# A change to a kernel

A Trainium2 kernel in Tile. Each change is traced through the code before it is run; then its result is given, and at the end why.

## The inputs

From the reference program:

~~~python
D_MODEL = 1024
BATCH = 1
SEQ = 512
DEPTH = 1
DEC_BATCH = 1
DEC_SEQ = 256
PAST_LEN = 128
DA_HEADS = 4
DA_HEAD_DIM = 64
DA_V_DIM = 2 * DA_HEAD_DIM
DA_WIDTH = DA_HEADS * DA_V_DIM
Q_BLOCK = 128
T5_BUCKETS = 32
T5_MAX_DIST = 128
GRID_W = 64
NA_HEADS = 8
NA_HEAD_DIM = 64
NA_WIDTH = NA_HEADS * NA_HEAD_DIM
NA_ROWS_MAX = 8
NA_COLS = 16
SPLIT_SIZES = (
    DA_HEADS * 2 * DA_HEAD_DIM,
    DA_HEADS * 2 * DA_HEAD_DIM,
    DA_WIDTH,
    DA_WIDTH,
    NA_WIDTH,
    NA_WIDTH,
    NA_WIDTH,
    NA_WIDTH,
    2 * D_MODEL,
)
IN_WIDTH = 4 * DA_WIDTH + 4 * NA_WIDTH + 2 * D_MODEL
NORM_EPS = 1e-6
SUBLN_EPS = 1e-5
kernel_name = "gated_diffattn_natten_encoder"
_drawn_inputs = setup_inputs
def setup_inputs(seed: int = 0) -> dict:
    key = jax.random.key(seed)
    ks = jax.random.split(key, 15)
    def nrm(k, shape, scale):
        return jax.random.normal(k, shape, jnp.float32) * scale
    return {
        "x_prompt": nrm(ks[0], (BATCH, SEQ, D_MODEL), 1.0),
        "x_sample": nrm(ks[1], (DEC_BATCH, DEC_SEQ, D_MODEL), 1.0),
        "t5_rel_bias": nrm(ks[2], (T5_BUCKETS, DA_HEADS), 0.5),
        "pre_norm_w": 1.0 + nrm(ks[3], (DEPTH, D_MODEL), 0.05),
        "post_norm_w": 1.0 + nrm(ks[4], (DEPTH, D_MODEL), 0.05),
        "w_in": nrm(ks[5], (DEPTH, D_MODEL, IN_WIDTH), D_MODEL ** -0.5),
        "lambda_q1": nrm(ks[6], (DEPTH, DA_HEAD_DIM), 0.1),
        "lambda_k1": nrm(ks[7], (DEPTH, DA_HEAD_DIM), 0.1),
        "lambda_q2": nrm(ks[8], (DEPTH, DA_HEAD_DIM), 0.1),
        "lambda_k2": nrm(ks[9], (DEPTH, DA_HEAD_DIM), 0.1),
        "subln_w": 1.0 + nrm(ks[10], (DEPTH, DA_V_DIM), 0.05),
        "na_rpb": nrm(ks[11], (DEPTH, NA_HEADS, 2 * NA_ROWS_MAX - 1, 2 * NA_COLS - 1), 0.5),
        "w_o_diff": nrm(ks[12], (DEPTH, DA_WIDTH, D_MODEL), DA_WIDTH ** -0.5),
        "w_o_na": nrm(ks[13], (DEPTH, NA_WIDTH, D_MODEL), NA_WIDTH ** -0.5),
        "w_out": nrm(ks[14], (DEPTH, D_MODEL, D_MODEL), D_MODEL ** -0.5),
    }
def setup_inputs(seed=0):
    import zlib
    import numpy as np
    out = dict(_drawn_inputs(seed))
    spreads = {}
    factors = {'lambda_q1': 3.009, 'lambda_k2': 8.0}
    for name, (base, spread) in spreads.items():
        noise = np.random.default_rng([zlib.crc32(name.encode()), seed]).standard_normal(out[name].shape)
        drawn = base * np.exp(spread * noise) if base else spread * noise
        out[name] = jnp.asarray(drawn.astype(out[name].dtype))
    for name, factor in factors.items():
        out[name] = (out[name] * factor).astype(out[name].dtype)
    return out
~~~

## The kernel

This version passes the check below.

~~~python
from contextlib import ExitStack
import numpy as np
import concourse.bass as bass
import concourse.tile as tile
from concourse import mybir
from concourse.bass_utils import run_bass_kernel_spmd
from concourse.masks import make_identity
F32 = mybir.dt.float32
F32R = mybir.dt.float32r
AF = mybir.ActivationFunctionType
ALU = mybir.AluOpType
P = 128
D = 1024
KT = 8
NP, NS = 512, 256
NT = NP + NS
TT = NT // P
MASKED = -1.0e30
def _bucket(rel):
    n = abs(rel)
    b = n if n < 8 else 8 + sum(n >= s for s in (12, 16, 23, 32, 46, 64, 91))
    return b + (16 if rel > 0 else 0)
def _onehot():
    oh = np.zeros((32, 1024), np.float32)
    for j in range(1023):
        oh[_bucket(511 - j), j] = 1.0
    return oh
def _masks():
    m = np.full((P, 4, 256), MASKED, np.float32)
    p = np.arange(P)[:, None]
    k = np.arange(256)[None, :]
    ci, cj = p // 8, k // 8
    m[:, 0][(cj >= ci) & (cj < ci + 16)] = 0.0
    m[:, 1][(p // 64) == (k // 128)] = 0.0
    for t in range(2):
        start = np.clip(32 * t + p // 4 - 8, 0, 48)
        cj = k // 4
        m[:, 2 + t][(cj >= start) & (cj < start + 16)] = 0.0
    return m
def _ap(t, off, dims):
    return bass.AP(tensor=t.tensor, offset=t.offset + off, ap=[t.ap[0]] + dims)
def encoder(ctx, tc, xT, x_p, x_s, wv, wt, wo, wout, pre_w, post_w, subln, t5, onehot,
            rpb, masks, lams, y_p, y_s):
    nc = tc.nc
    def mm(*a, **k):
        return tc.keep_in_program_order(nc.tensor.matmul(*a, **k))
    def transpose(*a):
        return tc.keep_in_program_order(nc.tensor.transpose(*a))
    def pool(name, stack=ctx, side="left", **kw):
        return stack.enter_context(tc.tile_pool(name=name, side=side, **kw))
    const = pool("const", bufs=1)
    wpool = pool("wpool", bufs=2)
    hT_ctx = ctx.enter_context(ExitStack())
    hpool = pool("hpool", hT_ctx, bufs=1)
    vB_ctx = ctx.enter_context(ExitStack())
    vBpool = pool("vBpool", vB_ctx, bufs=1)
    vA_ctx = ctx.enter_context(ExitStack())
    vApool = pool("vApool", vA_ctx, bufs=1)
    dps = pool("dps", bufs=2, space=bass.MemoryType.PSUM)
    sps = pool("sps", bufs=2, space=bass.MemoryType.PSUM)
    tps = pool("tps", bufs=2, space=bass.MemoryType.PSUM)
    def dense_tile(nm):
        return dps.tile([P, 1024], F32, tag="d", name=nm)
    def sc_tile(nm):
        return sps.tile([P, 512], F32, tag="s", name=nm)
    def tp_tile(nm):
        return tps.tile([P, 512], F32, tag="t", name=nm)
    prew = const.tile([P, KT], F32, name="prew")
    nc.sync.dma_start(prew, pre_w)
    ident = const.tile([P, P], F32, name="ident")
    make_identity(nc, ident)
    mhalf = const.tile([P, TT], F32, name="mhalf")
    nc.vector.memset(mhalf, -0.5)
    def load_raw(src, nm):
        raw = wpool.tile([P, 1024], F32, tag="raw", name=nm)
        nc.sync.dma_start(raw, src)
        return raw
    def split(raw, nm, dst=None):
        hi = (dst or wpool).tile([P, 1024], F32R, tag="hi", bufs=2, name=nm + "h")
        lo = (dst or wpool).tile([P, 1024], F32R, tag="lo", bufs=2, name=nm + "l")
        nc.scalar.copy(hi, raw)
        nc.vector.tensor_tensor(lo, raw, hi.bitcast(F32), ALU.subtract)
        return hi, lo
    def load_w(src, nm, dst=None):
        return split(load_raw(src, nm), nm, dst)
    def project(whi, wlo, rhs, kts, nm):
        ps = dense_tile(nm)
        for n, (kw, kr) in enumerate(kts):
            a, z = n == 0, n == len(kts) - 1
            wh = whi[:, kw * P:(kw + 1) * P]
            wl = wlo[:, kw * P:(kw + 1) * P]
            rh, rl = rhs[kr]
            for w_, r_, s, e in ((wh, rh, a, False), (wh, rl, False, False), (wl, rh, False, z)):
                mm(ps[:, 0:NP], w_, r_[:, 0:NP], start=s, stop=e)
                mm(ps[:, NP:NT], w_, r_[:, NP:NT], start=s, stop=e)
            yield 0.98
        return ps
    def split_to(hi, lo, src):
        nc.scalar.copy(hi, src)
        nc.vector.tensor_tensor(lo, src, hi.bitcast(F32), ALU.subtract)
    def tok_rows(xp, xs, j):
        if j < 4:
            return bass.AP(tensor=xp.tensor, offset=xp.offset + 16 * j * D,
                           ap=[[D, 16], [64 * D, 8], [1, D]])
        return bass.AP(tensor=xs.tensor, offset=xs.offset + 32 * (j - 4) * D,
                       ap=[[D, 32], [64 * D, 4], [1, D]])
    st = ctx.enter_context(ExitStack())
    spool = pool("start", st, side="right", bufs=1)
    xk = [spool.tile([P, NT], F32, name=f"x{k}") for k in range(KT)]
    raws = []
    for k in range(KT):
        nc.sync.dma_start(xk[k], xT[:, k])
        if k % 2 == 0 and k < 4:
            raws.append(load_raw(wv[k // 2], f"wv{k // 2}"))
    vA = [vApool.tile([P, 512], F32, name=f"vA{j}") for j in range(TT)]
    vB = [vBpool.tile([P, 512], F32, name=f"vB{j}") for j in range(TT)]
    ssq = spool.tile([P, TT], F32, name="ssq")
    junk = spool.tile([P, D], F32, name="junk")
    rstd = const.tile([P, TT], F32, name="rstd")
    xp_hl = []
    def xprep(k):
        hi = hpool.tile([P, NT], F32R, tag=f"h{k}", name=f"xh{k}")
        lo = hpool.tile([P, NT], F32R, tag=f"l{k}", name=f"xl{k}")
        nc.scalar.activation(hi, xk[k], AF.Copy, scale=prew[:, k:k + 1])
        nc.vector.scalar_tensor_tensor(lo, xk[k], prew[:, k:k + 1], hi.bitcast(F32),
                                       ALU.mult, ALU.subtract)
        xp_hl.append((hi, lo))
    def v_psum(nm):
        a = [dense_tile(f"{nm}d{i}") for i in range(2)]
        b = [sc_tile(f"{nm}s{i}") for i in range(2)]
        return [a[0][:, 0:512], a[0][:, 512:1024], a[1][:, 0:512], a[1][:, 512:1024], b[0], b[1]]
    def v_mms(out, k, hl, whi, wlo, first, last):
        s = (k % 2) * 512
        xh, xl = hl
        for j in range(TT):
            t = slice(j * P, (j + 1) * P)
            mm(out[j], xh[:, t], whi[:, s:s + 512], start=first, stop=False)
            mm(out[j], xh[:, t], wlo[:, s:s + 512], start=False, stop=False)
            mm(out[j], xl[:, t], whi[:, s:s + 512], start=False, stop=last)
    va_ps = v_psum("va")
    w = None
    for k in range(KT):
        xprep(k)
        if k % 2 == 0:
            i = k // 2
            w = split(raws[i] if i < len(raws) else load_raw(wv[i], f"wv{i}"), f"wv{i}")
        v_mms(va_ps, k, xp_hl[k], w[0], w[1], k == 0, k == KT - 1)
    for j in range(TT):
        xn = spool.tile([P, D], F32, tag="xn", bufs=2, name=f"xn{j}")
        nc.sync.dma_start(xn, tok_rows(x_p, x_s, j))
        nc.scalar.activation(junk, xn, AF.Square, accum_out=ssq[:, j:j + 1])
    ms = spool.tile([P, TT], F32, name="ms")
    nc.vector.tensor_scalar(ms, ssq, 1.0 / D, 1e-6, ALU.mult, ALU.add)
    nc.gpsimd.tensor_tensor(rstd, ms, mhalf, ALU.pow)
    ones = spool.tile([P, P], F32, name="ones")
    nc.vector.memset(ones, 1.0)
    diag = spool.tile([P, TT, P], F32, name="diag")
    rb = spool.tile([P, NT], F32, name="rb")
    rp = [tp_tile("rp0"), tp_tile("rp1")]
    for j in range(TT):
        nc.vector.tensor_scalar(diag[:, j], ident, rstd[:, j:j + 1], None, ALU.mult)
        mm(rp[j // 4][:, (j % 4) * P:(j % 4 + 1) * P], ones, diag[:, j], start=True, stop=True)
    nc.vector.tensor_copy(rb[:, 0:NP], rp[0])
    nc.vector.tensor_copy(rb[:, NP:NT], rp[1][:, 0:NS])
    for j in range(TT):
        nc.scalar.activation(vA[j], va_ps[j], AF.Copy, scale=rstd[:, j:j + 1])
    hT = []
    for k in range(KT):
        hf = spool.tile([P, NT], F32, tag="hf", bufs=2, name=f"hf{k}")
        nc.vector.scalar_tensor_tensor(hf, xk[k], prew[:, k:k + 1], rb, ALU.mult, ALU.mult)
        hi = hpool.tile([P, NT], F32R, tag=f"h{k}", name=f"hh{k}")
        lo = hpool.tile([P, NT], F32R, tag=f"l{k}", name=f"hl{k}")
        split_to(hi, lo, hf)
        hT.append((hi, lo))
    vb_ps = v_psum("vb")
    for k in range(KT):
        if k % 2 == 0:
            w = load_w(wv[4 + k // 2], f"wv{4 + k // 2}")
        v_mms(vb_ps, k, hT[k], w[0], w[1], k == 0, k == KT - 1)
    for j in range(TT):
        nc.scalar.copy(vB[j], vb_ps[j])
    dpool = pool("dram", bufs=1, space=bass.MemoryType.DRAM)
    t5s = const.tile([32, 4], F32, name="t5s")
    nc.sync.dma_start(t5s, t5)
    sub8 = const.tile([P, 1], F32, name="sub8")
    nc.sync.dma_start(sub8, subln)
    nc.vector.tensor_scalar(sub8, sub8, 0.8, None, ALU.mult)
    msk = const.tile([P, 4, 256], F32, name="msk")
    nc.sync.dma_start(msk, masks)
    ohs = spool.tile([32, 512], F32, tag="oh", bufs=2, name="ohs0")
    ohs2 = spool.tile([32, 512], F32, tag="oh", bufs=2, name="ohs1")
    nc.sync.dma_start(ohs, onehot[:, 0:512])
    nc.sync.dma_start(ohs2, onehot[:, 512:1024])
    g_dram = dpool.tile([4, 1024], F32, name="g_dram")
    for i, o_ in enumerate((ohs, ohs2)):
        gp = tp_tile(f"gp{i}")
        mm(gp[0:4, :], t5s, o_, start=True, stop=True)
        gs = spool.tile([4, 512], F32, tag="gs", bufs=1, name=f"gs{i}")
        nc.vector.tensor_copy(gs, gp[0:4, :])
        nc.sync.dma_start(g_dram[:, i * 512:(i + 1) * 512], gs)
    lv = spool.tile([P, 4, 64], F32, name="lv")
    nc.sync.dma_start(lv, bass.AP(tensor=lams.tensor, offset=lams.offset,
                                  ap=[[0, P], [64, 4], [1, 64]]))
    lsum = const.tile([P, 2], F32, name="lsum")
    for i in range(2):
        nc.vector.tensor_tensor(lv[:, 2 * i], lv[:, 2 * i], lv[:, 2 * i + 1], ALU.mult)
        nc.vector.tensor_reduce(lsum[:, i:i + 1], lv[:, 2 * i], mybir.AxisListType.X, ALU.add)
    nc.scalar.activation(lsum, lsum, AF.Exp)
    nlam = const.tile([P, 1], F32, name="nlam")
    nc.vector.tensor_tensor(nlam, lsum[:, 1:2], lsum[:, 0:1], ALU.subtract)
    nc.vector.tensor_scalar(nlam, nlam, 0.2, None, ALU.subtract)
    st.close()
    upool = pool("upool", side="right", bufs=1)
    zpool = pool("zpool", side="right", bufs=4)
    com = ctx.enter_context(ExitStack())
    stk = pool("stk", com, side="right", bufs=8)
    ppool = pool("ppool", com, side="right", bufs=5)
    ptpool = pool("ptpool", com, side="right", bufs=2)
    small = pool("small", com, side="right", bufs=4)
    aS = ctx.enter_context(ExitStack())
    apool = pool("apool", aS, side="right", bufs=1)
    u = [(upool.tile([P, NT], F32R, name=f"uh{k}"), upool.tile([P, NT], F32R, name=f"ul{k}"))
         for k in range(KT)]
    lo_half, hi_half = slice(0, 64), slice(64, P)
    def stack_tiles(nm):
        return stk.tile([P, NT], F32R, tag="stk", name=nm)
    def make_q(ps, nm):
        out = []
        for m, (own, oth) in enumerate(((lo_half, hi_half), (hi_half, lo_half))):
            t = stack_tiles(f"{nm}{m}")
            nc.scalar.activation(t[own], ps[own, 0:NT], AF.Copy, scale=0.125)
            nc.vector.scalar_tensor_tensor(t[oth], ps[own, 0:NT], 0.125, t[own].bitcast(F32),
                                           ALU.mult, ALU.subtract)
            out.append(t)
        return out
    def make_k(ps, nm):
        out = []
        for m, (own, oth) in enumerate(((lo_half, hi_half), (hi_half, lo_half))):
            th, tl = stack_tiles(f"{nm}h{m}"), stack_tiles(f"{nm}l{m}")
            nc.scalar.copy(th[own], ps[own, 0:NT])
            nc.vector.tensor_tensor(tl[own], ps[own, 0:NT], th[own].bitcast(F32), ALU.subtract)
            nc.vector.tensor_copy(th[oth], th[own].bitcast(F32))
            nc.vector.tensor_copy(tl[oth], tl[own].bitcast(F32))
            out.append((th, tl))
        return out
    all_k = [(k, k) for k in range(KT)]
    def proj_w(i, nm):
        whi, wlo = load_w(wt[i], nm)
        return (yield from project(whi, wlo, hT, all_k, nm + "p"))
    def make_z(i, nm):
        ps = yield from proj_w(i, nm)
        z = zpool.tile([P, NT], F32, tag="z", name=nm + "z")
        nc.scalar.activation(z, ps[:, 0:NT], AF.Silu)
        return z
    def a_bias(h):
        bp = apool.tile([P, 560], F32, tag="bp", bufs=2, name=f"bp{h}")
        bs = apool.tile([P, 288], F32, tag="bs", bufs=1, name=f"bs{h}")
        nc.sync.dma_start(bp, bass.AP(tensor=g_dram.tensor, offset=g_dram.offset + h * 1024,
                                      ap=[[1, 16], [64, 8], [1, 560]]))
        nc.sync.dma_start(bs, bass.AP(tensor=g_dram.tensor, offset=g_dram.offset + h * 1024 + 256,
                                      ap=[[1, 32], [64, 4], [1, 288]]))
        return bp, bs
    def a_group(h, t0, nq, rows, gi):
        nk = nq * P
        x = {}
        key = ("A", h, t0)
        def scores(i):
            nm = f"{h}_{t0}_{i}"
            q0 = t0 + i * P
            qs, ks = val["q", h], val["k", h]
            bias = val["bias", h][gi]
            if i == 0:
                x["linv"] = small.tile([P, 4, 2], F32, tag="linv", name=f"linv{h}_{t0}")
                x["ss"] = small.tile([P, 4], F32, tag="ss", name=f"ss{h}_{t0}")
            linv = x["linv"]
            pm = []
            st_ = small.tile([P, 4], F32, tag="st", name=f"st{nm}")
            sc2 = None
            for m in range(2):
                if nk == 512:
                    sc = sc_tile(f"sc{nm}{m}")
                else:
                    sc2 = sc2 if sc2 is not None else sc_tile(f"sc{nm}")
                    sc = sc2[:, m * nk:(m + 1) * nk]
                mm(sc, qs[m][:, q0:q0 + P], ks[m][0][:, t0:t0 + nk], start=True, stop=False)
                mm(sc, qs[m][:, q0:q0 + P], ks[m][1][:, t0:t0 + nk], start=False, stop=True)
                p = ppool.tile([P, 512], F32, tag="p", name=f"p{nm}{m}")
                b = _ap(bias, (64 * rows - 1) + (P // rows) * i, [[-1, 64], [-64, rows]])
                nc.vector.tensor_tensor_reduce(
                    out=p[:, 0:nk].rearrange("p (c r) -> p c r", r=rows),
                    in0=sc.rearrange("p (c r) -> p c r", r=rows), in1=b, scale=-1.0,
                    scalar=3.0e38, op0=ALU.add, op1=ALU.min, accum_out=st_[:, m:m + 1])
                nc.scalar.activation(p[:, 0:nk], p[:, 0:nk], AF.Exp, bias=st_[:, m:m + 1],
                                     scale=-1.0, accum_out=st_[:, 2 + m:3 + m])
                pm.append(p)
            nc.vector.reciprocal(linv[:, i], st_[:, 2:4])
            cf = small.tile([P, 1], F32, tag="cf", name=f"cf{nm}")
            nc.vector.tensor_scalar(cf, linv[:, i, 1:2], st_[:, 2:3], nlam, ALU.mult, ALU.mult)
            nc.vector.scalar_tensor_tensor(pm[0][:, 0:nk], pm[1][:, 0:nk], cf, pm[0][:, 0:nk],
                                           ALU.mult, ALU.add)
            x["p", i] = pm[0]
            return 4 * nk / 2400
        def turn(i):
            nm = f"{h}_{t0}_{i}"
            pt = tp_tile(f"pt{nm}")
            for k in range(nq):
                transpose(pt[:, k * P:(k + 1) * P], x["p", i][:, k * P:(k + 1) * P], ident)
            pT = ptpool.tile([P, 512], F32, tag="pT", name=f"pT{nm}")
            nc.scalar.copy(pT[:, 0:nk], pt[:, 0:nk])
            x["t", i] = pT
            return nq * 0.109
        def pv(i):
            nm = f"{h}_{t0}_{i}"
            if i == 0:
                x["o"] = tp_tile(f"o{h}_{t0}")
            o = x["o"][:, i * P:(i + 1) * P]
            for k in range(nq):
                mm(o, x["t", i][:, k * P:(k + 1) * P], vA[t0 // P + k][:, h * P:(h + 1) * P],
                   start=k == 0, stop=k == nq - 1)
            jk = ppool.tile([P, P], F32, tag="jk", bufs=1, name=f"jk{nm}")
            nc.scalar.activation(jk, o, AF.Square, scale=x["linv"][:, i, 0:1],
                                 accum_out=x["ss"][:, i:i + 1])
            if i == nq - 1:
                norm()
            return nq * 0.218
        def norm():
            nm = f"{h}_{t0}"
            fr = small.tile([P, 4], F32, tag="fr", name=f"fr{nm}")
            nc.vector.tensor_scalar(fr[:, 0:nq], x["ss"][:, 0:nq], 1.0 / 128.0, 1e-5,
                                    ALU.mult, ALU.add)
            nc.gpsimd.tensor_tensor(fr[:, 0:nq], fr[:, 0:nq], mhalf[:, 0:nq], ALU.pow)
            nc.vector.tensor_tensor(fr[:, 0:nq], fr[:, 0:nq], x["linv"][:, 0:nq, 0], ALU.mult)
            on = ppool.tile([P, 512], F32, tag="p", name=f"on{nm}")
            for i in range(nq):
                nc.vector.tensor_scalar(on[:, i * P:(i + 1) * P], x["o"][:, i * P:(i + 1) * P],
                                        fr[:, i:i + 1], None, ALU.mult)
            x["on"] = on
        def out():
            nm = f"{h}_{t0}"
            ot = tp_tile(f"ot{nm}")
            for i in range(nq):
                transpose(ot[:, i * P:(i + 1) * P], x["on"][:, i * P:(i + 1) * P], ident)
            uf = ppool.tile([P, 512], F32, tag="p", name=f"uf{nm}")
            nc.vector.scalar_tensor_tensor(uf[:, 0:nk], ot[:, 0:nk], sub8,
                                           val["z", h][:, t0:t0 + nk], ALU.mult, ALU.mult)
            split_to(u[h][0][:, t0:t0 + nk], u[h][1][:, t0:t0 + nk], uf[:, 0:nk])
            return nq * 0.109
        s = {}
        for i in range(nq):
            deps = [(("k", h), 7.0)] + ([(key + ("s", i - 1), 1.4)] if i else [])
            s["s", i] = (key + ("s", i), deps, lambda i=i: scores(i))
            s["t", i] = (key + ("t", i), [(key + ("s", i), 4.5)], lambda i=i: turn(i))
            s["v", i] = (key + ("v", i), [(key + ("t", i), 1.4)], lambda i=i: pv(i))
        s["o"] = (key + ("o",), [(key + ("v", nq - 1), 4.5), (("z", h), 2.0)], out)
        return s
    def a_head(h):
        p, q = a_group(h, 0, 4, 8, 0), a_group(h, NP, 2, 4, 1)
        order = [p["s", 0], p["s", 1], p["t", 0], p["s", 2], p["v", 0], p["t", 1], p["s", 3],
                 p["v", 1], p["t", 2], q["s", 0], p["v", 2], p["t", 3], q["s", 1], p["v", 3],
                 q["t", 0], p["o"], q["v", 0], q["t", 1], q["v", 1], q["o"]]
        return order
    def rpb_run(dst, h, base, cols, rows, n):
        nc.sync.dma_start(dst, bass.AP(tensor=rpb.tensor, offset=rpb.offset + h * 481 + base,
                                       ap=[[1, cols], [31, rows], [1, n]]))
    def b_bias(bpool, pr):
        bm = [bpool.tile([P, 2, 256], F32, tag=f"bm{i}", name=f"bm{pr}_{i}") for i in range(4)]
        for hh in range(2):
            h = 2 * pr + hh
            r0 = bpool.tile([P, 249], F32, tag="r0", bufs=2, name=f"r0_{h}")
            r1 = bpool.tile([P, 233], F32, tag="r1", bufs=2, name=f"r1_{h}")
            rpb_run(r0, h, 0, 16, 8, 249)
            rpb_run(r1[0:64], h, 8, 8, 8, 233)
            rpb_run(r1[64:P], h, 16, 8, 8, 233)
            nc.vector.tensor_tensor(bm[0][:, hh].rearrange("p (c r) -> p c r", r=8),
                                    msk[:, 0].rearrange("p (c r) -> p c r", r=8),
                                    _ap(r0, 248, [[-1, 32], [-31, 8]]), ALU.add)
            nc.vector.tensor_tensor(bm[1][:, hh].rearrange("p (a c r) -> p a c r", a=2, r=8),
                                    msk[:, 1].rearrange("p (a c r) -> p a c r", a=2, r=8),
                                    _ap(r1, 232, [[0, 2], [-1, 16], [-31, 8]]), ALU.add)
            for t in range(2):
                r2 = bpool.tile([P, 157], F32, tag="r2", bufs=2, name=f"r2_{h}_{t}")
                rpb_run(r2, h, 84 + 32 * t, 32, 4, 157)
                nc.vector.tensor_tensor(bm[2 + t][:, hh].rearrange("p (c r) -> p c r", r=4),
                                        msk[:, 2 + t].rearrange("p (c r) -> p c r", r=4),
                                        _ap(r2, 156, [[-1, 64], [-31, 4]]), ALU.add)
        return bm
    def b_pair(pr):
        x = {}
        key = ("B", pr)
        def shape(i):
            if i < 3:
                return (lambda t: t[:, 64 + i * P:64 + (i + 1) * P],
                        lambda t: t[:, i * P:(i + 2) * P],
                        lambda t: t[:, 64 + i * P:64 + (i + 1) * P], (i, i + 1), 0)
            if i == 3:
                return (lambda t: t, lambda t: _ap(t, 0, [[384, 2], [1, 128]]),
                        lambda t: _ap(t, 0, [[448, 2], [1, 64]]), (0, 3), 1)
            return (lambda t: t[:, NP + (i - 4) * P:NP + (i - 3) * P],
                    lambda t: t[:, NP:NT],
                    lambda t: t[:, (i - 4) * P:(i - 3) * P], (4, 5), i - 2)
        def scores(i):
            nm = f"{pr}_{i}"
            qs, ks, bm = val["bq", pr], val["bk", pr], val["bm", pr]
            qsl, ksl, _, _, bt = shape(i)
            if i == 3:
                qe = []
                for hh in range(2):
                    e = stk.tile([P, P], F32R, tag="qe", bufs=2, name=f"qe{pr}_{hh}")
                    nc.vector.tensor_copy(e.rearrange("p (a c) -> p a c", a=2),
                                          _ap(qs[hh].bitcast(F32), 0, [[448, 2], [1, 64]]))
                    qe.append(e)
                qs = qe
            sc = sc_tile(f"bs{nm}")
            for hh in range(2):
                o = sc[:, hh * 256:(hh + 1) * 256]
                mm(o, qsl(qs[hh]), ksl(ks[hh][0]), start=True, stop=False)
                mm(o, qsl(qs[hh]), ksl(ks[hh][1]), start=False, stop=True)
            p = ppool.tile([P, 512], F32, tag="p", name=f"bp{nm}")
            st_ = small.tile([P, 4], F32, tag="st", name=f"bst{nm}")
            for hh in range(2):
                f = slice(hh * 256, (hh + 1) * 256)
                nc.vector.tensor_tensor_reduce(
                    out=p[:, f], in0=sc[:, f], in1=bm[bt][:, hh], scale=-1.0, scalar=3.0e38,
                    op0=ALU.add, op1=ALU.min, accum_out=st_[:, hh:hh + 1])
                nc.scalar.activation(p[:, f], p[:, f], AF.Exp, bias=st_[:, hh:hh + 1], scale=-1.0,
                                     accum_out=st_[:, 2 + hh:3 + hh])
            li = small.tile([P, 2], F32, tag="li", name=f"bli{nm}")
            nc.vector.reciprocal(li, st_[:, 2:4])
            for hh in range(2):
                f = slice(hh * 256, (hh + 1) * 256)
                nc.vector.tensor_scalar(p[:, f], p[:, f], li[:, hh:hh + 1], None, ALU.mult)
            x["p", i] = p
            return 0.44
        def turn(i):
            nm = f"{pr}_{i}"
            pt = tp_tile(f"bpt{nm}")
            for k in range(4):
                transpose(pt[:, k * P:(k + 1) * P], x["p", i][:, k * P:(k + 1) * P], ident)
            pT = ptpool.tile([P, 512], F32, tag="pT", name=f"bpT{nm}")
            nc.scalar.copy(pT, pt)
            x["t", i] = pT
            return 0.44
        def pv(i):
            nm = f"{pr}_{i}"
            _, _, osl, vts, _ = shape(i)
            if i in (0, 4):
                x["o"] = tp_tile(f"ob{nm}")
            o_p, pT = x["o"], x["t", i]
            for hh in range(2):
                h = 2 * pr + hh
                for k in range(2):
                    mm(osl(o_p[hh * 64:(hh + 1) * 64]), vB[vts[k]][:, h * 64:(h + 1) * 64],
                       pT[:, (2 * hh + k) * P:(2 * hh + k + 1) * P], start=k == 0, stop=k == 1)
            if i in (3, 5):
                t0, n = (0, NP) if i == 3 else (NP, NS)
                uf = ppool.tile([P, 512], F32, tag="p", name=f"buf{nm}")
                nc.vector.tensor_tensor(uf[:, 0:n], o_p[:, 0:n], val["bz", pr][:, t0:t0 + n],
                                        ALU.mult)
                uh, ul = u[4 + pr]
                split_to(uh[:, t0:t0 + n], ul[:, t0:t0 + n], uf[:, 0:n])
            return 0.88
        s = {}
        for i in range(6):
            deps = [(("bk", pr), 7.0)] + ([(key + ("s", i - 2), 1.6)] if i > 1 else [])
            s["s", i] = (key + ("s", i), deps, lambda i=i: scores(i))
            s["t", i] = (key + ("t", i), [(key + ("s", i), 3.8)], lambda i=i: turn(i))
            s["v", i] = (key + ("v", i), [(key + ("t", i), 1.4)]
                         + ([(("bz", pr), 2.0)] if i == 3 else []), lambda i=i: pv(i))
        return [s[a, i] for a, i in (("s", 0), ("s", 1), ("t", 0), ("s", 2), ("v", 0), ("t", 1),
                                     ("s", 3), ("v", 1), ("t", 2), ("s", 4), ("v", 2), ("t", 3),
                                     ("s", 5), ("v", 3), ("t", 4), ("v", 4), ("t", 5), ("v", 5))]
    val, ended = {}, {}
    def weave(dense, steps):
        now, dense_left = 0.0, True
        steps = list(steps)
        while steps or dense_left:
            if steps:
                name, deps, emit = steps[0]
                known = all(d in ended for d, _ in deps)
                ready = max([ended[d] + lat for d, lat in deps], default=0.0) if known else None
                if known and (ready <= now or not dense_left):
                    now = max(now, ready) + emit()
                    ended[name] = now
                    steps.pop(0)
                    continue
            try:
                got = next(dense)
                if isinstance(got, tuple):
                    ended[got] = now
                else:
                    now += got
            except StopIteration:
                dense_left = False
    def dense_work():
        for h in range(4):
            val["q", h] = make_q((yield from proj_w(3 * h, f"qa{h}")), f"qa{h}s")
            val["k", h] = make_k((yield from proj_w(3 * h + 1, f"ka{h}")), f"ka{h}s")
            yield ("k", h)
            val["z", h] = yield from make_z(3 * h + 2, f"za{h}")
            yield ("z", h)
        for pr in range(4):
            val["bq", pr] = make_q((yield from proj_w(12 + 3 * pr, f"qb{pr}")), f"qb{pr}s")
            val["bk", pr] = make_k((yield from proj_w(13 + 3 * pr, f"kb{pr}")), f"kb{pr}s")
            yield ("bk", pr)
            val["bz", pr] = yield from make_z(14 + 3 * pr, f"zb{pr}")
            yield ("bz", pr)
        for c in range(1):
            yield from make_gates(c)
    def make_gates(c):
        val["g", c] = []
        for s in range(2):
            ps = yield from proj_w(24 + 2 * c + s, f"g{c}{s}")
            g = zpool.tile([P, NT], F32, tag="z", name=f"gt{c}{s}")
            nc.scalar.activation(g, ps[:, 0:NT], AF.Sigmoid)
            val["g", c].append(g)
    b_ctx = ctx.enter_context(ExitStack())
    def start_b():
        vA_ctx.close()
        aS.close()
        val["bpool"] = pool("bpool", b_ctx, bufs=1)
        val["bm", 0] = b_bias(val["bpool"], 0)
        return 0.0
    def bias_step(kind, n):
        def emit():
            if kind == "A":
                val["bias", n] = a_bias(n)
            else:
                val["bm", n] = b_bias(val["bpool"], n)
            return 0.0
        return ((kind, "bias", n), [], emit)
    steps = [bias_step("A", 0)]
    for h in range(4):
        ah = a_head(h)
        if h < 3:
            ah.insert(1, bias_step("A", h + 1))
        steps += ah
    steps.append((("startB",), [], start_b))
    for pr in range(4):
        bp = b_pair(pr)
        if pr < 3:
            bp.insert(13, bias_step("B", pr + 1))
        steps += bp
    weave(dense_work(), steps)
    b_ctx.close()
    vB_ctx.close()
    com.close()
    mpool = pool("mpool", side="right", bufs=1)
    merged = [(mpool.tile([P, NT], F32R, name=f"mh{k}"), mpool.tile([P, NT], F32R, name=f"ml{k}"))
              for k in range(KT)]
    def merge(c):
        if c > 0:
            yield from make_gates(c)
        gates = val["g", c]
        whi, wlo = load_w(wo[c], f"wo{c}")
        for s in range(2):
            ps = yield from project(whi, wlo, u, [(4 * s + k, 4 * s + k) for k in range(4)],
                                    f"y{c}{s}")
            nc.vector.tensor_tensor(gates[s], gates[s], ps[:, 0:NT], ALU.mult)
        mf = mpool.tile([P, NT], F32, tag="mf", bufs=2, name=f"mf{c}")
        nc.vector.tensor_tensor(mf, gates[0], gates[1], ALU.add)
        split_to(merged[c][0], merged[c][1], mf)
    for c in range(KT):
        for _ in merge(c):
            pass
    hT_ctx.close()
    fpool = pool("fpool", bufs=1)
    postb = mpool.tile([P, D], F32, name="postb")
    nc.sync.dma_start(postb, bass.AP(tensor=post_w.tensor, offset=post_w.offset,
                                     ap=[[0, P], [1, D]]))
    yt = [fpool.tile([P, D], F32, name=f"yt{j}") for j in range(TT)]
    sq = const.tile([P, 2, TT], F32, name="sq")
    o_ps = v_psum("o1")
    for i in range(4):
        whi, wlo = load_w(wout[i], f"wx{i}")
        for kk in range(2):
            k = 2 * i + kk
            mh, ml = merged[k]
            f = slice(kk * 512, (kk + 1) * 512)
            for j in range(TT):
                t = slice(j * P, (j + 1) * P)
                mm(o_ps[j], mh[:, t], whi[:, f], start=k == 0, stop=False)
                mm(o_ps[j], mh[:, t], wlo[:, f], start=False, stop=False)
                mm(o_ps[j], ml[:, t], whi[:, f], start=False, stop=k == KT - 1)
    w2 = [None] * 4
    for i in (2, 3, 0, 1):
        w2[i] = load_w(wout[4 + i], f"wy{i}", fpool if i >= 2 else None)
    for j in range(TT):
        nc.vector.tensor_copy(yt[j][:, 0:512], o_ps[j])
        jk = mpool.tile([P, 512], F32, tag="mf", bufs=2, name=f"jf{j}")
        nc.scalar.activation(jk, yt[j][:, 0:512], AF.Square, accum_out=sq[:, 0, j:j + 1])
    for j in range(TT):
        xr = fpool.tile([P, D], F32, tag="xr", bufs=2, name=f"xr{j}")
        nc.sync.dma_start(xr, tok_rows(x_p, x_s, j))
        ps = dense_tile(f"o2_{j}")[:, 0:512]
        t = slice(j * P, (j + 1) * P)
        order = (4, 5, 6, 7, 0, 1, 2, 3)
        for k in order:
            mh, ml = merged[k]
            f = slice((k % 2) * 512, (k % 2 + 1) * 512)
            whi, wlo = w2[k // 2]
            mm(ps, mh[:, t], whi[:, f], start=k == order[0], stop=False)
            mm(ps, mh[:, t], wlo[:, f], start=False, stop=False)
            mm(ps, ml[:, t], whi[:, f], start=False, stop=k == order[-1])
        jk = mpool.tile([P, 512], F32, tag="mf", bufs=2, name=f"jg{j}")
        nc.scalar.activation(jk, ps, AF.Square, accum_out=sq[:, 1, j:j + 1])
        rs = const.tile([P, 1], F32, tag="rs", bufs=2, name=f"rs{j}")
        nc.vector.tensor_tensor(rs, sq[:, 0, j:j + 1], sq[:, 1, j:j + 1], ALU.add)
        nc.vector.tensor_scalar(rs, rs, 1.0 / D, 1e-6, ALU.mult, ALU.add)
        nc.gpsimd.tensor_tensor(rs, rs, mhalf[:, 0:1], ALU.pow)
        for s, src in ((0, yt[j][:, 0:512]), (1, ps)):
            f = slice(s * 512, (s + 1) * 512)
            nc.vector.scalar_tensor_tensor(yt[j][:, f], src, rs, postb[:, f], ALU.mult, ALU.mult)
            nc.vector.tensor_tensor(yt[j][:, f], yt[j][:, f], xr[:, f], ALU.add)
        nc.sync.dma_start(tok_rows(y_p, y_s, j), yt[j])
def _layout(i):
    x_p = np.ascontiguousarray(i["x_prompt"][0])
    x_s = np.ascontiguousarray(i["x_sample"][0])
    xp = x_p.reshape(8, 64, D).transpose(1, 0, 2).reshape(NP, D)
    xs = x_s.reshape(4, 64, D).transpose(1, 0, 2).reshape(NS, D)
    xT = np.concatenate([xp, xs]).T.reshape(KT, P, NT).transpose(1, 0, 2)
    w = i["w_in"][0]
    def cols(a, n):
        return w[:, a:a + n].reshape(KT, P, n).transpose(1, 0, 2)
    def pairs(m):
        return m.reshape(4, 2, P, 512).transpose(0, 2, 1, 3).reshape(4, P, 1024)
    order = []
    for h in range(4):
        order += [h * P, 512 + h * P, 1536 + h * P]
    for h in range(4):
        order += [2048 + h * P, 2560 + h * P, 3584 + h * P]
    for c in range(8):
        order += [4096 + c * P, 5120 + c * P]
    wt = np.stack([cols(a, P).reshape(P, 1024) for a in order])
    wv = np.concatenate([pairs(w[:, a:a + 512]) for a in (1024, 3072)])
    wo = np.concatenate([i["w_o_diff"][0], i["w_o_na"][0]])
    wo = wo.reshape(KT, P, KT, P).transpose(2, 1, 0, 3).reshape(KT, P, 1024)
    wx = i["w_out"][0]
    wout = np.concatenate([pairs(wx[:, 0:512]), pairs(wx[:, 512:1024])])
    tab = np.zeros((8, 481), np.float32)
    tab[:, 8:473] = i["na_rpb"][0].reshape(8, 465)
    lams = np.stack([i[n][0] for n in ("lambda_q1", "lambda_k1", "lambda_q2", "lambda_k2")])
    return {
        "xT": xT, "x_p": x_p, "x_s": x_s, "wv": wv, "wt": wt, "wo": wo, "wout": wout,
        "pre_w": i["pre_norm_w"][0].reshape(KT, P).T, "post_w": i["post_norm_w"][0],
        "subln": i["subln_w"][0].reshape(P, 1), "t5": i["t5_rel_bias"], "onehot": _onehot(),
        "rpb": tab[:, ::-1], "masks": _masks(), "lams": lams,
    }
def kernel(**inputs):
    import concourse.bacc as bacc
    arrays = {k: np.ascontiguousarray(v) for k, v in
              _layout({k: np.asarray(v) for k, v in inputs.items()}).items()}
    nc = bacc.Bacc("TRN2", target_bir_lowering=False, num_devices=1)
    args = [nc.dram_tensor(n, a.shape, mybir.dt.from_np(a.dtype), kind="ExternalInput").ap()
            for n, a in arrays.items()]
    outs = [nc.dram_tensor(n, s, F32, kind="ExternalOutput").ap()
            for n, s in (("y_p", (NP, D)), ("y_s", (NS, D)))]
    with tile.TileContext(nc) as tc, ExitStack() as ctx:
        encoder(ctx, tc, *args, *outs)
    r = run_bass_kernel_spmd(nc, [arrays], core_ids=[0])
    res = r.results[0]
    return res["y_p"].reshape(1, NP, D), res["y_s"].reshape(1, NS, D)
~~~

## The check

Each version is built for the chip and then run in the instruction-level simulator with its race detector on. The run must end, and the outputs must be finite and agree with the reference within bounds. A version can fail by a data race, a semaphore race, a deadlock, NaN or inf, wrong values, a read of memory that it has not written, or a refusal by the build. The simulator fills memory that was never written with NaN and refuses most reads of bytes that still belong to an earlier tile. Tile gives a tile its slot at its first write; tiles of one tag take their slots in the order in which the code first writes them, while other ready work may be reordered; a deadlock over slots is found when the kernel is built.

## Change 1, to the kernel above

~~~diff
--- before.py
+++ after.py
@@ -16,6 +16,7 @@
 NT = NP + NS
 TT = NT // P
 MASKED = -1.0e30
+LAT = dict(st=6.5, tv=2.0, vo=7.0, ss=2.0, ks=8.0)
 def _bucket(rel):
     n = abs(rel)
     b = n if n < 8 else 8 + sum(n >= s for s in (12, 16, 23, 32, 46, 64, 91))
@@ -273,7 +274,7 @@
                 x["linv"] = small.tile([P, 4, 2], F32, tag="linv", name=f"linv{h}_{t0}")
                 x["ss"] = small.tile([P, 4], F32, tag="ss", name=f"ss{h}_{t0}")
             linv = x["linv"]
-            pm = []
+            pm, scs = [], []
             st_ = small.tile([P, 4], F32, tag="st", name=f"st{nm}")
             sc2 = None
             for m in range(2):
@@ -284,6 +285,8 @@
                     sc = sc2[:, m * nk:(m + 1) * nk]
                 mm(sc, qs[m][:, q0:q0 + P], ks[m][0][:, t0:t0 + nk], start=True, stop=False)
                 mm(sc, qs[m][:, q0:q0 + P], ks[m][1][:, t0:t0 + nk], start=False, stop=True)
+                scs.append(sc)
+            for m, sc in enumerate(scs):
                 p = ppool.tile([P, 512], F32, tag="p", name=f"p{nm}{m}")
                 b = _ap(bias, (64 * rows - 1) + (P // rows) * i, [[-1, 64], [-64, rows]])
                 nc.vector.tensor_tensor_reduce(
@@ -347,11 +350,11 @@
             return nq * 0.109
         s = {}
         for i in range(nq):
-            deps = [(("k", h), 7.0)] + ([(key + ("s", i - 1), 1.4)] if i else [])
+            deps = [(("k", h), LAT["ks"])] + ([(key + ("s", i - 1), LAT["ss"])] if i else [])
             s["s", i] = (key + ("s", i), deps, lambda i=i: scores(i))
-            s["t", i] = (key + ("t", i), [(key + ("s", i), 4.5)], lambda i=i: turn(i))
-            s["v", i] = (key + ("v", i), [(key + ("t", i), 1.4)], lambda i=i: pv(i))
-        s["o"] = (key + ("o",), [(key + ("v", nq - 1), 4.5), (("z", h), 2.0)], out)
+            s["t", i] = (key + ("t", i), [(key + ("s", i), LAT["st"])], lambda i=i: turn(i))
+            s["v", i] = (key + ("v", i), [(key + ("t", i), LAT["tv"])], lambda i=i: pv(i))
+        s["o"] = (key + ("o",), [(key + ("v", nq - 1), LAT["vo"]), (("z", h), 2.0)], out)
         return s
     def a_head(h):
         p, q = a_group(h, 0, 4, 8, 0), a_group(h, NP, 2, 4, 1)
@@ -461,10 +464,10 @@
             return 0.88
         s = {}
         for i in range(6):
-            deps = [(("bk", pr), 7.0)] + ([(key + ("s", i - 2), 1.6)] if i > 1 else [])
+            deps = [(("bk", pr), LAT["ks"])] + ([(key + ("s", i - 2), LAT["ss"])] if i > 1 else [])
             s["s", i] = (key + ("s", i), deps, lambda i=i: scores(i))
-            s["t", i] = (key + ("t", i), [(key + ("s", i), 3.8)], lambda i=i: turn(i))
-            s["v", i] = (key + ("v", i), [(key + ("t", i), 1.4)]
+            s["t", i] = (key + ("t", i), [(key + ("s", i), LAT["st"])], lambda i=i: turn(i))
+            s["v", i] = (key + ("v", i), [(key + ("t", i), LAT["tv"])]
                          + ([(("bz", pr), 2.0)] if i == 3 else []), lambda i=i: pv(i))
         return [s[a, i] for a, i in (("s", 0), ("s", 1), ("t", 0), ("s", 2), ("v", 0), ("t", 1),
                                      ("s", 3), ("v", 1), ("t", 2), ("s", 4), ("v", 2), ("t", 3),
~~~

### Trace

1. The diff, hunk by hunk.
- Hunk 1 adds the module constant `LAT` with keys st, tv, vo, ss, ks. No buffer is touched.
- Hunk 2, in `a_group.scores`, makes `pm, scs = [], []`, two Python lists.
- Hunk 3 ends the first `for m in range(2)` loop after the two matmuls with `scs.append(sc)` and opens `for m, sc in enumerate(scs):` around the softmax part. It touches PSUM tag "s" (bufs=2, [P,512] F32, one bank each), SBUF tag "p" (bufs=5) and `st_`.
- Hunk 4 changes latencies in `a_group`'s `deps`, `s["t", i]`, `s["v", i]` and `s["o"]`. These move the interleaving that `weave` makes between dense work and steps.
- Hunk 5 does the same for `b_pair`.

2. Names. `LAT["ks"]`, `LAT["ss"]`, `LAT["st"]`, `LAT["tv"]` and `LAT["vo"]` all exist in `LAT = dict(st=6.5, tv=2.0, vo=7.0, ss=2.0, ks=8.0)`. In the second loop, `m`, `sc`, `bias`, `rows`, `i`, `nk`, `st_`, `nm` and `pm` are all bound. `p` inside `scores` is local. This closes.

3. Slots of tag "s", nk = 512. For m=0, `sc_tile` makes tile A, first written by the first matmul. For m=1, tile B is first written by the third matmul. With bufs=2, A and B are live together.
Does B's first write need a release that comes only after a later instruction in this same step? B takes the slot of the tile two back, which is the m=1 tile of the previous scores step. Its last reader is the `tensor_tensor_reduce` there, issued earlier. A likewise takes the slot of the previous m=0 tile. No third "s" tile is written before A's reader, because the next `sc_tile` is in a later scores step. Two slots suffice exactly, and no cycle arises.

4. nk = 256. `sc2` is one tile, with m=0 in columns 0:256 and m=1 in 256:512 of the same bank. Formerly the order was mm m0, mm m0, reduce m0, then mm m1, mm m1, reduce m1. Now all four matmuls precede both reductions.
Does the m=1 matmul with start=True spoil the m=0 result? The Trainium skill's PSUM page says `first_mm` clears has_written bits over the whole bank's written quadrants, not data. The m=0 group has already had its stop matmul, so no later m=0 matmul accumulates. The m=1 group then overwrites its own columns and adds on the second matmul, because its first one set the bits. M is 128, so all quadrants are alike. The m=0 data stays, and the reduce reads it.
The list holds two slices of one tile, `sc2[:, 0:256]` and `sc2[:, 256:512]`, distinct access patterns made before the append, so the loop variable does not rebind them. The reads then follow both groups, so Vector reads no longer alternate with matmul writes in that bank; Tile orders the same-bank pair.

5. The softmax loop itself. For m=0: `p` is first written by the reduce into `p[:, 0:nk]`, then Exp in place on ScalarE, with `st_[:, 0]` and `st_[:, 2]`. For m=1: `st_[:, 1]` and `st_[:, 3]`. `linv` reads `st_[:, 2:4]`, both written. `pm` receives p0 and p1 in order, so `pm[0]` still pairs with `st_[:, 2]`. The values match the former ones, as each `sc` enumerates with its own `m`.

6. Now the latencies. What order does `weave` keep? Only `steps[0]` is ever considered, so the steps' order among themselves is fixed by the lists. The dense generator's order is fixed too. Only the merge point moves. Larger latencies let more dense yields pass before a step. Which tiles cross the two streams? Dense writes "d" (2), "raw"/"hi"/"lo" (2), "stk" (8), "z" (4). Steps read `val["q"]`, `val["k"]`, `val["z"]` and write "s", "t", "p".

7. "stk" has 8 slots. One head's q takes 2 and its k takes 4, so 6 per head. Head h+1's q makes 8 and its k needs head h's first slots back.
If dense runs further ahead, does a k tile's write of head h+1 get emitted before the scores of head h that read the q slots it reuses? Within `make_k` of head 1 four tiles (9 to 12 in order) take slots of head 0's q and k tiles, whose readers are head 0's score steps, up to `q["s", 1]`.
If those reads are issued in program order after the dense writes, the writes wait on the release while the kept PE order puts dense projections first. That is the possible cycle. The timing must be counted.

8. Head 0. One dense yield is 0.98, so a projection of 8 yields is 7.84. `("k", 0)` ends at 15.68. The first score is ready at 23.68 with ks=8.0; za0 runs 15.68 to 23.52, then yields ("z",0), and qa1 begins. One qa1 yield brings now to 24.50; s0 is emitted, adding 4·512/2400 = 0.853, to 25.35.
The A-bias step for head 1 then emits at once. s1 waits until 27.35: three yields, to 28.29, then emit, 29.15. t0 is ready at 25.35+6.5=31.85: three yields, 32.09, emit, 32.52. That is 7 qa1 yields. s2 is ready at 31.15, so it emits at once, 33.38. v0 is ready at 34.52: two yields give 35.34; the eighth ends qa1 and the ninth starts ka1. emit, 36.21.

9. Continue. t1 is ready at 29.15+6.5=35.65: emit, 36.65. s3 is ready at 35.38: emit, 37.50. v1 is ready at 38.65: two ka1 yields to 39.46 (3 done), emit, 40.33. t2 is ready at 39.88: emit, 40.77. q s0 depends on k only: emit, 0.427, 41.19. v2 is ready at 42.77: two yields, 43.15 (5 done), emit, 44.03. t3 is ready at 44.00: emit, 44.46. q s1 is ready at 43.19: emit, 44.89.
At that point ka1 is at 5 of 8 yields, so every head 0 score precedes `make_k` of head 1. The cycle does not occur here. The margin is three yields, about 2.9.

10. Later heads. v3 is ready at 46.46: two yields, 46.85, emit, 47.72. q t0 is ready at 41.19+6.5=47.69: emit, 47.94. p o is ready at 54.72: one yield ends ka1 at 48.92, ("k",1), and then six za1 yields to 54.80, emit, 55.24. q v0, t1 (ready 51.39) emit, about 55.9; q v1 is ready near 57.9, two yields end za1; emit, 58.2. q o is ready at 65.2: seven qa2 yields, 65.1, and the eighth, 66.1.
Head 1's s0 is ready at 48.92+8.0, already past, so it starts near 66.3 with qa2 complete, eight yields later than head 0's start relative to qa. Its scores take about 21 units from s0 to q s1, in head 0 with 12 dense yields after the first (yield 1 of qa1 to 5 of ka1). For head 1 that puts dense at 8+12=20 yields past qa2's start.

11. Sixteen yields finish ka2, so `make_k` of head 2 is emitted before head 1's last scores. Order of "stk" allocations: head 1 q (7,8), k (9–12), head 2 q (13,14), k (15–18). Tiles 15 and 16 take slots of head 1's q and k tiles, still to be read by `q["s", 1]`. Vector and ScalarE copies of `make_k` for head 2 then wait on matmuls that come later in PE program order.
PE meanwhile continues with za2: its "d" slot is the second one (qa2 evicted, ka2 held), so za2 runs; qb and later projections would need ka2's "d" slot released.

12. Is that already a cycle? PE reaches head 1's late scores after za2's part. But the softmax of those scores and preceding turns needs Vector and ScalarE. If Vector's or ScalarE's queue keeps program order, the blocked `make_k` copies stand before the reductions that free "s" slots, and the remaining scores wait on these. Tile may reorder ready work on Vector and ScalarE, since only PE is under `keep_in_program_order`. The scheduler can therefore pick the reductions first, while `make_k` has no slot yet.
"stk" allocation order is preserved, and the scores themselves write no "stk". So a blocked write alone forms no cycle: the scores of head 1 need "s", "p", "st" and other `small` slots, the bias and their own q and k, but no "stk" slot.

13. Does the PE order close the loop through "d"? Before head 1's final score, PE has only about four yields of za2, whose `d` slot is qa2's, released by `make_q` of tiles 13 and 14 (slots of head 0's tiles, long read). It also needs "hi"/"lo" slots, which free on ka1-type projections. So the last score runs, q is released, and `make_k` proceeds. A cycle would need dense a further full projection ahead, through qa3 to ka3, which has no free "d" slot.

14. Head 2 and onward: lag adds. Head 1's tail has p o's wait and q o's wait of about seven yields each again; dense gains about 33 yields per head against 24 per head. 15. Correction of steps 10 and 14 by dense-yield count. Head 0's s0 comes after yield 25 and q s1 after 37. Then v3 takes 2 (39), p o 7 (46), q v1 3 (49) and q o 8 (57). A head therefore uses 32 yields, against 24 that its own projections supply. Head 1's s0 is at about 57 and its last score at 69. Here ka2 ends at 64 and qa3 starts after 72, so 69 is still safe, by three yields. Head 2's s0 is at about 89 and its last score at about 101.

16. Head 3's dense work is qa3 72–80, ka3 80–88, za3 88–96, and qb0 starts after 96. `make_k` of head 3 writes "stk" tiles 21–24, in slots of 13–18: head 2's q and k tiles. Those are read by every head 2 score through m=0 and m=1, up to yield 101. So ka3's "d" tile cannot be fully read before head 2's q s1 has run.
"d" alternates qa3, ka3, za3, qb0, so qb0 takes ka3's slot. Its first matmul is traced after yield 96, ahead of head 2's last scores, and `keep_in_program_order` holds it there. The matmul waits for `make_k`, `make_k` for the scores, and the scores stand behind the matmul. Reordering Vector or ScalarE does not break it.

17. Is it the change that does this? With 1.4, 4.5, 1.4 and 4.5 the same count gives roughly 2+2+1+1+2+1+5+2+5 = 21 yields per head, under 24, so dense never drifts ahead.

18. Weighing. The split loop of steps 3 to 5 is correct, and no value changes. The latencies are the fault: dense drifts about eight yields per head and closes a slot cycle over "stk" and "d" near head 2. It depends on hand counts with about five yields of margin, and no schedule freedom avoids it. The forecast is a deadlock found at build.

Verdict before the run: it deadlocks (chance of passing: 17 in 100).

### Result

The version deadlocked.

~~~text
DeadlockException: Deadlock detected!
Tile kb0sh0_2150 (needed by I-2152, InstTensorCopy from kernel.py::241) is waiting for a slot of tag 'stk' of pool 'stk' (bufs=8); all of that tag's slots are held by ka3sh0_1764, ka3sh1_1770, ka3sl0_1765, ka3sl1_1771, qa3s0_1692, qa3s1_1695, qb0s0_2070, qb0s1_2073.
Tile kb1p_2364 (needed by I-2365, InstMatmult from kernel.py::47) is waiting for a slot of tag 'd' of pool 'dps' (bufs=2); all of that tag's slots are held by kb0p_2082, qb1p_2236.
Tile qb2h_2614 (needed by I-2616, InstTensorCopy from kernel.py::82) is waiting for a slot of tag 'hi' of pool 'wpool' (bufs=2); all of that tag's slots are held by kb1h_2360, zb1h_2538.
Tile zb2_2845 (needed by I-2846, InstDMACopy from kernel.py::77) is waiting for a slot of tag 'raw' of pool 'wpool' (bufs=2); all of that tag's slots are held by kb2_2684, qb2_2612.
If the tiles on a line above must be live at the same time, raise bufs= for their tag or give some of them another tag.
  line 660, in kernel: with tile.TileContext(nc) as tc, ExitStack() as ctx:
~~~

## Trying a fix

Step 16 found this cycle, one head early. Here `kb0sh0` lacks a "stk" slot, all eight held by `qa3`, `ka3` and `qb0`; `kb1p` wants the "d" slot of `kb0p` and is kept ahead of head 3's last scores. Every `make_k`, of heads and pairs, must follow the previous group's last scores.

~~~diff
--- before.py
+++ after.py
@@ -498,5 +498,8 @@
         for h in range(4):
             val["q", h] = make_q((yield from proj_w(3 * h, f"qa{h}")), f"qa{h}s")
-            val["k", h] = make_k((yield from proj_w(3 * h + 1, f"ka{h}")), f"ka{h}s")
+            kp = yield from proj_w(3 * h + 1, f"ka{h}")
+            while h > 0 and ("A", h - 1, NP, "s", 1) not in ended:
+                yield 0.1
+            val["k", h] = make_k(kp, f"ka{h}s")
             yield ("k", h)
             val["z", h] = yield from make_z(3 * h + 2, f"za{h}")
@@ -504,5 +507,9 @@
         for pr in range(4):
             val["bq", pr] = make_q((yield from proj_w(12 + 3 * pr, f"qb{pr}")), f"qb{pr}s")
-            val["bk", pr] = make_k((yield from proj_w(13 + 3 * pr, f"kb{pr}")), f"kb{pr}s")
+            kp = yield from proj_w(13 + 3 * pr, f"kb{pr}")
+            last = ("B", pr - 1, "s", 5) if pr > 0 else ("A", 3, NP, "s", 1)
+            while last not in ended:
+                yield 0.1
+            val["bk", pr] = make_k(kp, f"kb{pr}s")
             yield ("bk", pr)
             val["bz", pr] = yield from make_z(14 + 3 * pr, f"zb{pr}")
~~~

Each wait advances the clock in `weave` until the last scores are traced, so at most 2 + 4 + 2 "stk" tiles are live when `make_k` starts, and six of them have had all their reads. The awaited steps depend only on keys already yielded, so the loops end. "z" needs four slots and is then safe too. No space is added and all latencies stay. A fault hidden in the "p" or "t" order is the remaining risk, a small one. Chance of passing: 90 in 100.

The patched version passed the check.

The pass confirms that, with `make_k` held back, the slot cycle is gone; neither edit was tested alone and the patched version was not run on a chip. The patch cures the fault but adds more order than needed: "must follow" is too strong, since the failing version got past `ka2` and `ka3`. It gives up some of the dense lead. "depend only on keys already yielded" is false: some keys are set as steps end.

## Why change 1 failed

The deciding rule is from code and message: a projection fixed earlier on PE must not need a slot whose release waits on a later score. Before the change nothing in the code enforced it. The shorter latencies did so by count: a head used about 20 dense yields, fewer than the 24 of its own three projections, so the dense stream built up no lead.

On a chip. The build stops while the instructions are being ordered, so no program exists and nothing reaches a chip.

The trace in hindsight. The forecast was right. Step 15's 32 yields against 24 decided it, and the mechanism of step 16 is right, but its site is one head early.
Step 10: after the "two yields end za1" q v1 needs a third, the first of qa2; q o is ready near 66.3 rather than "65.2"; head 1 starts near 67.3 rather than "66.3", one ka2 yield later, and "20 yields" is 21.
Step 11: "qb and later projections" should be ka3 and later, since qa3 takes za2's slot.
Step 14: "about 33" is 32, corrected in step 15.
Step 15: 69 is safe, but not only "by three yields": the block would fall on ka3, which starts after yield 80.
Step 16: "qb0 takes ka3's slot" is false; the slot of an already read tile serves, and the block falls on the next k projection. For head 2 that is `kb0`, after yield 104, so 101 passes; for head 3, `kb1`, 133 against 128.
Step 17: "21 yields" is 20.
Step 18: "near head 2" is head 3.

To carry over. When a change to estimated latencies moves the merge of two streams kept in order on one engine, count per repeat how much one stream consumes against what it supplies. Then check whether the accumulated lead makes an earlier matmul need a slot that only a later one releases.
